# Moving the first gate, value and last-block transfers from the gate-matrix phase into the expert phase, and adding a warming matmul to the shared attention steps

A Trainium2 kernel in raw Bass, reviewed for correctness before it was run.

## The reference

~~~python
import math
import jax, jax.numpy as jnp
from jax import lax
import numpy as np
D_MODEL = 1024
BATCH = 1
SEQ = 128
DEPTH = 2
DEC_BATCH = 1
DEC_SEQ = 512
PAST_LEN = 128
GRID_W = 64
EPS = 1e-6
ML_HEADS = 4
ML_DIM = 64
ML_WIDTH = ML_HEADS * ML_DIM
ML_CHUNK = 128
CM_GROUPS = 4
CM_DIM = 64
CM_WIDTH = CM_GROUPS * CM_DIM
CM_CHUNK = 128
MLA_HEADS = 8
MLA_NOPE = 64
MLA_ROPE = 32
MLA_V = 64
MLA_Q_RANK = 256
MLA_KV_RANK = 256
MLA_WIDTH = MLA_HEADS * MLA_V
MLA_QBLOCK = 128
ROPE_AXIS = MLA_ROPE // 2
ROPE_THETA = 10000.0
MIX_WIDTH = ML_WIDTH + CM_WIDTH + MLA_WIDTH
IN_SPLITS = (ML_WIDTH, ML_WIDTH, ML_WIDTH, ML_WIDTH, ML_HEADS, ML_HEADS, ML_HEADS, ML_HEADS, CM_WIDTH, CM_WIDTH, MLA_Q_RANK, MLA_KV_RANK, MLA_ROPE)
IN_COLS = 4 * ML_WIDTH + 4 * ML_HEADS + 2 * CM_WIDTH + MLA_Q_RANK + MLA_KV_RANK + MLA_ROPE
PEER_HEADS = 8
PEER_NKEYS = 128
PEER_EXPERTS = PEER_NKEYS * PEER_NKEYS
PEER_DKEY = 256
PEER_TOPK = 16
PEER_TOKBLOCK = 128
kernel_name = 'hybrid_mlstm_sgu_mla_peer_diffusion_step'
def rmsnorm(x, g):
    xf = x.astype(jnp.float32)
    y = xf * lax.rsqrt(jnp.mean(xf * xf, axis=-1, keepdims=True) + EPS)
    return (y * g.astype(jnp.float32)).astype(x.dtype)
def split_cols(proj):
    out = []
    off = 0
    for w in IN_SPLITS:
        out.append(proj[..., off:off + w])
        off += w
    return out
def mlstm_chunkwise(q, k, v, i_pre, f_pre, C0, n0, m0):
    B, T, H, Dh = q.shape
    L = ML_CHUNK
    nc = T // L
    f32 = jnp.float32
    def to_chunks(a):
        return a.astype(f32).reshape(B, nc, L, H, Dh).transpose(1, 0, 3, 2, 4)
    def gates_to_chunks(a):
        return a.astype(f32).reshape(B, nc, L, H).transpose(1, 0, 3, 2)
    qc = to_chunks(q)
    kc = to_chunks(k) * (Dh ** -0.5)
    vc = to_chunks(v)
    ic = gates_to_chunks(i_pre)
    lfc = jax.nn.log_sigmoid(gates_to_chunks(f_pre))
    causal = jnp.tril(jnp.ones((L, L), dtype=bool))
    def step(carry, xs):
        C, n, m = carry
        qb, kb, vb, ib, lfb = xs
        b = jnp.cumsum(lfb, axis=-1)
        d = jnp.where(causal, b[..., :, None] - b[..., None, :] + ib[..., None, :], -jnp.inf)
        m_inter = b + m[..., None]
        m_t = jnp.maximum(m_inter, d.max(-1))
        w_intra = jnp.exp(d - m_t[..., None])
        w_inter = jnp.exp(m_inter - m_t)
        sw = jnp.einsum('bhtd,bhsd->bhts', qb, kb) * w_intra
        num = jnp.einsum('bhts,bhse->bhte', sw, vb) + w_inter[..., None] * jnp.einsum('bhtd,bhde->bhte', qb, C)
        den = sw.sum(-1) + w_inter * jnp.einsum('bhtd,bhd->bht', qb, n)
        h = num / jnp.maximum(jnp.abs(den), jnp.exp(-m_t))[..., None]
        b_end = b[..., -1]
        log_w = b_end[..., None] - b + ib
        m_new = jnp.maximum(b_end + m, log_w.max(-1))
        w_k = jnp.exp(log_w - m_new[..., None])
        decay = jnp.exp(b_end + m - m_new)
        C_new = decay[..., None, None] * C + jnp.einsum('bhs,bhsd,bhse->bhde', w_k, kb, vb)
        n_new = decay[..., None] * n + jnp.einsum('bhs,bhsd->bhd', w_k, kb)
        return (C_new, n_new, m_new), h
    (C, n, m), h = lax.scan(step, (C0.astype(f32), n0.astype(f32), m0.astype(f32)), (qc, kc, vc, ic, lfc))
    h = h.transpose(1, 0, 3, 2, 4).reshape(B, T, H, Dh)
    return h.astype(q.dtype), C, n, m
def chunk_spatial_gating(u, v, norm_g, ws, bs):
    B, T, _ = v.shape
    nc = T // CM_CHUNK
    vn = rmsnorm(v, norm_g).reshape(B, nc, CM_CHUNK, CM_GROUPS, CM_DIM)
    mixed = jnp.einsum('gts,bnsgd->bntgd', ws, vn) + bs.T[None, None, :, :, None]
    return u * mixed.reshape(B, T, CM_WIDTH)
def axial_angles(rows):
    row = jnp.repeat(jnp.arange(rows, dtype=jnp.float32), GRID_W)
    col = jnp.tile(jnp.arange(GRID_W, dtype=jnp.float32), rows)
    freqs = ROPE_THETA ** (-jnp.arange(0, ROPE_AXIS, 2, dtype=jnp.float32) / ROPE_AXIS)
    return row[:, None] * freqs, col[:, None] * freqs
def rotate(x, ang):
    ang = ang.reshape((ang.shape[0],) + (1,) * (x.ndim - 3) + (ang.shape[-1],))
    cos = jnp.cos(ang).astype(x.dtype)
    sin = jnp.sin(ang).astype(x.dtype)
    x1, x2 = jnp.split(x, 2, axis=-1)
    return jnp.concatenate([x1 * cos - x2 * sin, x2 * cos + x1 * sin], axis=-1)
def axial_rope(x, angles):
    ang_r, ang_c = angles
    return jnp.concatenate([rotate(x[..., :ROPE_AXIS], ang_r), rotate(x[..., ROPE_AXIS:], ang_c)], axis=-1)
def mla_kv(ckv_n, w_ukv):
    B, S, _ = ckv_n.shape
    kv = (ckv_n @ w_ukv).reshape(B, S, MLA_HEADS, MLA_NOPE + MLA_V)
    return kv[..., :MLA_NOPE], kv[..., MLA_NOPE:]
def mla_attention(q_nope, q_rope, k_nope, k_rope, v):
    B, Tq, H, _ = q_nope.shape
    nb = Tq // MLA_QBLOCK
    scale = (MLA_NOPE + MLA_ROPE) ** -0.5
    def blocks(a):
        return a.reshape((B, nb, MLA_QBLOCK) + a.shape[2:]).swapaxes(0, 1)
    def one(args):
        qn, qr = args
        s = jnp.einsum('bqhd,bkhd->bhqk', qn, k_nope) + jnp.einsum('bqhd,bkd->bhqk', qr, k_rope)
        p = jax.nn.softmax(s.astype(jnp.float32) * scale, axis=-1).astype(v.dtype)
        return jnp.einsum('bhqk,bkhd->bqhd', p, v)
    out = lax.map(one, (blocks(q_nope), blocks(q_rope)))
    return out.swapaxes(0, 1).reshape(B, Tq, H * MLA_V)
def peer_layer(h, w_q, subkeys, u_tab, v_tab):
    B, T, D = h.shape
    xb = h.reshape(-1, PEER_TOKBLOCK, D)
    half = PEER_DKEY // 2
    def one(xt):
        q = (xt @ w_q).reshape(PEER_TOKBLOCK, PEER_HEADS, 2, half)
        s1 = jnp.einsum('thd,kd->thk', q[:, :, 0], subkeys[0])
        s2 = jnp.einsum('thd,kd->thk', q[:, :, 1], subkeys[1])
        v1, i1 = lax.top_k(s1, PEER_TOPK)
        v2, i2 = lax.top_k(s2, PEER_TOPK)
        cand = (v1[..., :, None] + v2[..., None, :]).reshape(PEER_TOKBLOCK, PEER_HEADS, PEER_TOPK * PEER_TOPK)
        cidx = (i1[..., :, None] * PEER_NKEYS + i2[..., None, :]).reshape(PEER_TOKBLOCK, PEER_HEADS, PEER_TOPK * PEER_TOPK)
        sc, pos = lax.top_k(cand, PEER_TOPK)
        eidx = jnp.take_along_axis(cidx, pos, axis=-1)
        g = jax.nn.softmax(sc.astype(jnp.float32), axis=-1).astype(xt.dtype)
        act = jax.nn.gelu(jnp.einsum('thkd,td->thk', jnp.take(u_tab, eidx, axis=0), xt))
        return jnp.einsum('thk,thkd->td', g * act, jnp.take(v_tab, eidx, axis=0))
    return lax.map(one, xb).reshape(B, T, D)
def trunk_layer(x, cvec, p, ml_state, ctx_cache, angles):
    B, T, _ = x.shape
    mod = (jax.nn.silu(cvec) @ p['ada_w'] + p['ada_b'])[:, None, :]
    sh1, sc1, g1, sh2, sc2, g2 = jnp.split(mod, 6, axis=-1)
    h = rmsnorm(x, p['norm1_g']) * (1 + sc1) + sh1
    (mq, mk, mv, mo, i_f, f_f, i_b, f_b, cu, cv, cq, ckv, kr) = split_cols(h @ p['w_in'])
    def hd(a):
        return a.reshape(B, T, ML_HEADS, ML_DIM)
    def rev(a):
        return jnp.flip(a, axis=1)
    gb = p['mlstm_gate_b']
    C0, n0, m0 = ml_state
    qh, kh, vh = hd(mq), hd(mk), hd(mv)
    hf, Cf, nf, mf = mlstm_chunkwise(qh, kh, vh, i_f + gb[0:4], f_f + gb[4:8], C0[:, 0], n0[:, 0], m0[:, 0])
    hb, Cb, nb_, mb = mlstm_chunkwise(rev(qh), rev(kh), rev(vh), rev(i_b + gb[8:12]), rev(f_b + gb[12:16]), C0[:, 1], n0[:, 1], m0[:, 1])
    ml_out = jax.nn.sigmoid(mo) * (hf + rev(hb)).reshape(B, T, ML_WIDTH)
    new_ml = (jnp.stack([Cf, Cb], axis=1), jnp.stack([nf, nb_], axis=1), jnp.stack([mf, mb], axis=1))
    cm_out = chunk_spatial_gating(cu, cv, p['cm_norm_g'], p['cm_ws'], p['cm_b'])
    q = (rmsnorm(cq, p['mla_q_norm_g']) @ p['mla_w_uq']).reshape(B, T, MLA_HEADS, MLA_NOPE + MLA_ROPE)
    q_nope, q_rope = q[..., :MLA_NOPE], q[..., MLA_NOPE:]
    ckv_n = rmsnorm(ckv, p['mla_kv_norm_g'])
    k_nope, vals = mla_kv(ckv_n, p['mla_w_ukv'])
    k_rope = kr
    if angles is not None:
        q_rope = axial_rope(q_rope, angles)
        k_rope = axial_rope(kr, angles)
    if ctx_cache is not None:
        ctx_ckv, ctx_kr = ctx_cache
        ck_nope, c_vals = mla_kv(ctx_ckv, p['mla_w_ukv'])
        k_nope = jnp.concatenate([ck_nope, k_nope], axis=1)
        vals = jnp.concatenate([c_vals, vals], axis=1)
        k_rope = jnp.concatenate([ctx_kr, k_rope], axis=1)
    att = mla_attention(q_nope, q_rope, k_nope, k_rope, vals)
    mix = jnp.concatenate([ml_out, cm_out, att], axis=-1) @ p['w_out']
    x = x + g1 * mix
    h2 = rmsnorm(x, p['norm2_g']) * (1 + sc2) + sh2
    x = x + g2 * peer_layer(h2, p['peer_w_q'], p['peer_subkeys'], p['peer_u'], p['peer_v'])
    return x, (ckv_n, kr), new_ml
def setup_inputs(seed: int = 0) -> dict:
    key = jax.random.key(seed)
    ks = jax.random.split(key, 40)
    f32 = jnp.float32
    def nrm(k, shape, s):
        return jax.random.normal(k, shape, f32) * s
    def gain(k, shape):
        return 1.0 + 0.05 * jax.random.normal(k, shape, f32)
    gk = jax.random.split(ks[30], 4)
    mlstm_gate_b = jnp.concatenate([
        nrm(gk[0], (DEPTH, ML_HEADS), 0.1), 3.0 + nrm(gk[1], (DEPTH, ML_HEADS), 0.1),
        nrm(gk[2], (DEPTH, ML_HEADS), 0.1), 3.0 + nrm(gk[3], (DEPTH, ML_HEADS), 0.1)], axis=-1)
    return {
        'x_prompt': nrm(ks[0], (BATCH, SEQ, D_MODEL), 1.0),
        'x_sample': nrm(ks[1], (DEC_BATCH, DEC_SEQ, D_MODEL), 1.0),
        'c': nrm(ks[2], (DEC_BATCH, D_MODEL), 1.0),
        'cache_mla_ckv': nrm(ks[3], (DEC_BATCH, DEPTH, PAST_LEN, MLA_KV_RANK), 1.0),
        'cache_mla_krope': nrm(ks[4], (DEC_BATCH, DEPTH, PAST_LEN, MLA_ROPE), 1.0),
        'state_mlstm_C': nrm(ks[5], (DEC_BATCH, DEPTH, 2, ML_HEADS, ML_DIM, ML_DIM), 0.1),
        'state_mlstm_n': nrm(ks[6], (DEC_BATCH, DEPTH, 2, ML_HEADS, ML_DIM), 0.1),
        'state_mlstm_m': nrm(ks[7], (DEC_BATCH, DEPTH, 2, ML_HEADS), 0.5),
        'c_ctx': nrm(ks[8], (D_MODEL,), 1.0),
        'norm1_g': gain(ks[9], (DEPTH, D_MODEL)),
        'ada_w': nrm(ks[10], (DEPTH, D_MODEL, 6 * D_MODEL), 0.5 * D_MODEL ** -0.5),
        'ada_b': nrm(ks[11], (DEPTH, 6 * D_MODEL), 0.02),
        'w_in': nrm(ks[12], (DEPTH, D_MODEL, IN_COLS), D_MODEL ** -0.5),
        'mlstm_gate_b': mlstm_gate_b,
        'cm_norm_g': gain(ks[13], (DEPTH, CM_WIDTH)),
        'cm_ws': nrm(ks[14], (DEPTH, CM_GROUPS, CM_CHUNK, CM_CHUNK), CM_CHUNK ** -0.5),
        'cm_b': nrm(ks[15], (DEPTH, CM_GROUPS, CM_CHUNK), 0.02),
        'mla_q_norm_g': gain(ks[16], (DEPTH, MLA_Q_RANK)),
        'mla_w_uq': nrm(ks[17], (DEPTH, MLA_Q_RANK, MLA_HEADS * (MLA_NOPE + MLA_ROPE)), MLA_Q_RANK ** -0.5),
        'mla_kv_norm_g': gain(ks[18], (DEPTH, MLA_KV_RANK)),
        'mla_w_ukv': nrm(ks[19], (DEPTH, MLA_KV_RANK, MLA_HEADS * (MLA_NOPE + MLA_V)), MLA_KV_RANK ** -0.5),
        'w_out': nrm(ks[20], (DEPTH, MIX_WIDTH, D_MODEL), MIX_WIDTH ** -0.5),
        'norm2_g': gain(ks[21], (DEPTH, D_MODEL)),
        'peer_w_q': nrm(ks[22], (DEPTH, D_MODEL, PEER_HEADS * PEER_DKEY), D_MODEL ** -0.5),
        'peer_subkeys': nrm(ks[23], (DEPTH, 2, PEER_NKEYS, PEER_DKEY // 2), (PEER_DKEY // 2) ** -0.5),
        'peer_u': nrm(ks[24], (DEPTH, PEER_EXPERTS, D_MODEL), D_MODEL ** -0.5),
        'peer_v': nrm(ks[25], (DEPTH, PEER_EXPERTS, D_MODEL), PEER_HEADS ** -0.5),
        'final_g': gain(ks[26], (D_MODEL,)),
    }
def reference(x_prompt, x_sample, c, cache_mla_ckv, cache_mla_krope, state_mlstm_C, state_mlstm_n, state_mlstm_m,
              c_ctx, norm1_g, ada_w, ada_b, w_in, mlstm_gate_b, cm_norm_g, cm_ws, cm_b, mla_q_norm_g, mla_w_uq,
              mla_kv_norm_g, mla_w_ukv, w_out, norm2_g, peer_w_q, peer_subkeys, peer_u, peer_v, final_g):
    def layer_params(l):
        return {'norm1_g': norm1_g[l], 'ada_w': ada_w[l], 'ada_b': ada_b[l], 'w_in': w_in[l],
                'mlstm_gate_b': mlstm_gate_b[l], 'cm_norm_g': cm_norm_g[l], 'cm_ws': cm_ws[l], 'cm_b': cm_b[l],
                'mla_q_norm_g': mla_q_norm_g[l], 'mla_w_uq': mla_w_uq[l], 'mla_kv_norm_g': mla_kv_norm_g[l],
                'mla_w_ukv': mla_w_ukv[l], 'w_out': w_out[l], 'norm2_g': norm2_g[l], 'peer_w_q': peer_w_q[l],
                'peer_subkeys': peer_subkeys[l], 'peer_u': peer_u[l], 'peer_v': peer_v[l]}
    b0 = x_prompt.shape[0]
    zero_state = (jnp.zeros((b0, 2, ML_HEADS, ML_DIM, ML_DIM), jnp.float32),
                  jnp.zeros((b0, 2, ML_HEADS, ML_DIM), jnp.float32),
                  jnp.zeros((b0, 2, ML_HEADS), jnp.float32))
    xc = x_prompt
    ckvs, krs, Cs, ns, ms = [], [], [], [], []
    for l in range(DEPTH):
        xc, (ckv_l, kr_l), (C_l, n_l, m_l) = trunk_layer(xc, c_ctx[None, :], layer_params(l), zero_state, None, None)
        ckvs.append(ckv_l)
        krs.append(kr_l)
        Cs.append(C_l)
        ns.append(n_l)
        ms.append(m_l)
    y_prompt = rmsnorm(xc, final_g)
    rows = x_sample.shape[1] // GRID_W
    angles = axial_angles(rows)
    xs = x_sample
    for l in range(DEPTH):
        state_l = (state_mlstm_C[:, l], state_mlstm_n[:, l], state_mlstm_m[:, l])
        xs, _, _ = trunk_layer(xs, c, layer_params(l), state_l, (cache_mla_ckv[:, l], cache_mla_krope[:, l]), angles)
    y_sample = rmsnorm(xs, final_g)
    return (y_prompt, y_sample, jnp.stack(ckvs, axis=1), jnp.stack(krs, axis=1), jnp.stack(Cs, axis=1),
            jnp.stack(ns, axis=1), jnp.stack(ms, axis=1))
_drawn_inputs = setup_inputs
def setup_inputs(seed=0):
    import zlib
    import numpy as np
    out = dict(_drawn_inputs(seed))
    spreads = {}
    factors = {'cache_mla_ckv': 2.971,
     'cache_mla_krope': 5.37,
     'state_mlstm_C': 4.49,
     'state_mlstm_n': 3.262,
     'state_mlstm_m': 6.268,
     'cm_norm_g': 2.676,
     'cm_b': 5.486,
     'mla_q_norm_g': 8.0}
    for name, (base, spread) in spreads.items():
        noise = np.random.default_rng([zlib.crc32(name.encode()), seed]).standard_normal(out[name].shape)
        drawn = base * np.exp(spread * noise) if base else spread * noise
        out[name] = __import__('jax').numpy.asarray(drawn.astype(out[name].dtype))
    for name, factor in factors.items():
        out[name] = (out[name] * factor).astype(out[name].dtype)
    return out
~~~

## The kernel before

This version passed the check below.

Parts that the change does not touch are left out, as marked.

~~~python
import math
from contextlib import ExitStack
import numpy as np
import concourse.bass as bass
from concourse import mybir
F32 = mybir.dt.float32
F32R = mybir.dt.float32r
BF16 = mybir.dt.bfloat16
U32 = mybir.dt.uint32
ALU = mybir.AluOpType
ACT = mybir.ActivationFunctionType
AX = mybir.AxisListType
P = 128
D = 1024
KD = D // P
DEPTH = 2
NT = 5
T = NT * P
NS = 4
EPS = 1e-6
H = 4
HD = 64
AH = 8
ROPE = 32
QK = HD + ROPE
KT = NT + 1
SCALE = float(QK) ** -0.5
RH = 8
TOP = 16
SLOTS = RH * TOP
NKEYS = 128
STAIRS = ((0, 1, 16, 0), (1, 3, 8, 16), (4, 4, 4, 40), (8, 8, 1, 56))
NCAND = 64
MASKED = -1e30
ROWS = 36
GB = 64
HOTS = 4
HALF = T // 2
GT = 2
TG = GT * P
TD = T - TG
NB = TD // GB
RING = 8
ROWS_AT = 5
PER = 4
BODY = 8
BODIES = NKEYS // BODY
EXPERTS = NKEYS * NKEYS
PASSES = ((0, 0), (0, 1), (1, 0))
MK, MV, MO, CU, CV, CQ, CKV = range(7)
CMQ, CSMALL = 7, 8
R_A, R_WK, R_WIN, R_EM = range(4)
def col(ap, n):
    return ap.unsqueeze(len(ap.shape)).to_broadcast(list(ap.shape) + [n])
class Counts:
# ... lines 56 to 59 left out
    def sem(self, name):
        if self.cleared:
            return self.cleared.pop()
        s = self.nc.alloc_semaphore(name)
# ... lines 64 to 72 left out
def build_program(nc, a, o):
    K = Counts(nc)
    ctx = ExitStack()
    def sb(name, shape, dt=F32, stack=ctx):
        return stack.enter_context(nc.sbuf_tensor(name, shape, dt))
# ... lines 78 to 87 left out
    ps = ctx.enter_context(nc.psum_tensor("ps", [P, 8, 512], F32))
    g_dram = nc.dram_tensor("g_dram", [2, 2, D], F32, kind="Internal").ap()
    c_dram = nc.dram_tensor("c_dram", [2, D], F32, kind="Internal").ap()
    gates_dram = nc.dram_tensor("gates_dram", [NB, P, NKEYS * GB], F32, kind="Internal").ap()
    def normalise(act, dve, pe, which, n, first=lambda: None, between=lambda t: None):
        sh, sc = 2 * which, 2 * which + 1
        xn, places = n["x_n"], n["places"]
        if act is not None:
            def high(t):
                act.wait_ge(n["ta"], t + 1)
                act.wait_ge(n["td"], t + 1)
                act.activation(n["hi"](t), n["whole"](t), ACT.Copy).then_inc(n["hs"], 1)
            act.activation(rstd[:, 0:NT], ss[:, 0:NT], ACT.Sqrt, bias=eps_col[:, 0:1], scale=1.0 / D).then_inc(n["rt"], 1)
            first()
# ... lines 102 to 112 left out
        if dve is not None:
# ... lines 114 to 121 left out
            def low(t):
                dve.wait_ge(n["hs"], t + 1)
                dve.tensor_tensor(n["lo"](t), n["whole"](t), n["hi"](t), ALU.subtract).then_inc(n["ls"], 1)
            scaled(0)
            for t in range(NT):
# ... lines 127 to 142 left out
        if pe is not None:
            for t in range(NT):
# ... lines 145 to 151 left out
                ins.then_inc(n["tp"], 1)
    def squares(act, sem, done, t, junk):
        act.activation(junk, x[:, t, :], ACT.Square, accum_out=ss[:, t:t + 1]).then_inc(sem, 1)
        act.wait_ge(sem, done + 1)
    PARTS = 6 * KD
    LOW_W = [7 + 5 * i for i in range(7)]
    MOD_SLOTS = 3
# ... lines 159 to 268 left out
    FIRST = (0, 1, 2, 4, 8, 12, 2 * KD)
# ... lines 270 to 333 left out
    def project(l):
        def done(c):
            return NT * (c + 1) if c < CMQ else NT * CMQ + 4 * (c - CMQ + 1)
        with nc.Block() as block:
# ... lines 338 to 396 left out
            def _(act):
                def high_w(c):
                    if c >= 1:
                        act.wait_ge(w_slot[c % 2], 16 * ((c + 1) // 2))
                    if c >= 2:
                        act.wait_ge(proj_psum, done(c - 2))
                        act.wait_ge(w_split, c - 1)
                    act.activation(w_hi[:, c % 2, :, :], w_raw[c % 2], ACT.Copy).then_inc(w_high, 1)
# ... lines 405 to 539 left out
    STEPS = 2 * NT
    STATES = 2 * (NT - 1)
    AHEAD = 3
    SHARED = 2 * (STEPS - AHEAD) + 1
    def mix_and_retrieve(l):
        units = [(h, t) for h in range(AH) for t in range(NT)]
        UNITS = len(units)
# ... lines 547 to 556 left out
        def score_bank(n):
            return 0 if n <= SHARED else (0, 6)[(n - SHARED) % 2]
        def out_bank(n):
            return 4 if n < SHARED else 4 + n % 2
        with nc.Block() as block:
            @block.sync
            def _(sp):
# ... lines 564 to 566 left out
                loads = [(normg[:, :, :], a["normg"][l].partition_broadcast(P)), (m0[:, :], a["m0"][l]), (sel8[:, :, :], a["sel8"]),
                         (maskb[:, :, :], a["maskb"]), (ident_b[:, :], a["ident_b"]), (wsT[:, :, :], a["wsT"][l]), (cmb[:, :], a["cmb"][l]),
                         (cn[:, :, 1, :, :], a["cn0"][l]),
                         (ckvT[:, :, P:2 * P], a["cacheT"][l]), (krT[HD:QK, P:2 * P], a["kr_cacheT"][l])]
# ... lines 571 to 608 left out
            def _(pe):
# ... lines 610 to 615 left out
                for _ in range(5):
                    pe.matmul(ps[:, 0, :], ident[:, :], proj_a[:, 0, :, :].rearrange("p a b -> p (a b)"), start=True, stop=True)
                for t in range(NT):
                    pe.wait_ge(normed, t + 1)
# ... lines 620 to 627 left out
                for t in range(NT):
                    for g in range(H):
                        ins = pe.matmul(gating(t)[:, g * HD:(g + 1) * HD], wsT[:, g, :],
                                        pj(t, CV)[:, g * HD:(g + 1) * HD], start=True, stop=True)
                ins.then_inc(sgu_psum, 1)
                pe.wait_ge(c_load, 48)
# ... lines 634 to 651 left out
                for r in range(8):
                    ins = pe.matmul(ps[:, 5, r * NT:(r + 1) * NT], sel8[:, r, :], r_dec[:, :], start=True, stop=True)
                ins.then_inc(cols_psum, 1)
                for h in range(ROWS_AT, AH):
# ... lines 656 to 658 left out
                def lead(n):
                    s, d, t = place_of(n)
                    span = slice(t * P, (t + 1) * P)
                    if n >= 1:
                        pe.wait_ge(sw_ready, n)
                    pe.matmul(ps[:, 5, :], ident_b[:, :], maskb[:, d, :], start=True, stop=False)
                    for m in range(H):
                        h = (m % 2) * 2 + m // 2
                        ins = pe.matmul(ps[:, 5, m * P:(m + 1) * P], sel8[:, d * H + h, :], r_u[:, span], start=False, stop=(m == H - 1))
                    ins.then_inc(w_psum, 1)
                def middle(n):
                    s, d, t = place_of(n)
                    span = slice(t * P, (t + 1) * P)
                    pe.wait_ge(w_exp, n + 1)
                    for m in range(H):
                        hp, hh = m // 2, m % 2
                        part = slice(hp * HD, (hp + 1) * HD)
                        ins = pe.matmul(ps[:, 5, m * P:(m + 1) * P], mkT[part, hh, span], mqT[part, hh, span],
                                        start=True, stop=True)
                        if m == 1:
                            ins.then_inc(upper_rows, 1)
                            pe.wait_ge(upper_rows, 2 * n + 1)
                    ins.then_inc(st_psum, 1)
                def back(n):
                    s, d, t = place_of(n)
                    span = slice(t * P, (t + 1) * P)
                    pe.wait_ge(sw_ready, n + 1)
                    if n >= 1:
# ... lines 687 to 690 left out
                    for m in range(H):
                        hp, hh = m // 2, m % 2
                        h = hh * 2 + hp
                        pe.matmul(ps[:, 6, h * (HD + 1):(h + 1) * (HD + 1)], swT[:, d, m * P:(m + 1) * P],
                                  v1[:, t, h, :], start=True, stop=True)
                    if s < NT - 1:
                        for m in range(H):
# ... lines 698 to 700 left out
                            pe.matmul(ps[hp * HD:(hp + 1) * HD, 6, at:at + HD + 1],
                                      kw[:, d, h * HD:(h + 1) * HD], v1[:, t, h, :], start=True, stop=True)
                    for m in range(H):
                        hp, hh = m // 2, m % 2
                        h = hh * 2 + hp
                        part = slice(hp * HD, (hp + 1) * HD)
                        ins = pe.matmul(ps[:, 7, h * (HD + 1):(h + 1) * (HD + 1)], mqT[part, hh, span],
                                        cn[part, d, s, hh, :], start=True, stop=True)
                        if m == 1:
                            ins.then_inc(upper_rows, 1)
# ... lines 711 to 729 left out
                def scores(n):
                    h, t = units[n]
                    lo, hi, _ = keys(t)
                    b = score_bank(n)
                    if n >= 1:
                        pe.wait_ge(p_ready, n if n <= SHARED else n - 1)
                    if n == SHARED + 1:
                        pe.wait_ge(nd_taken, STEPS)
                    q = qT[0:QK, h, t * P:(t + 1) * P]
                    mid = min(hi, lo + 512)
                    ins = pe.matmul(ps[:, b, 0:mid - lo], q, kT[0:QK, h, lo:mid], start=True, stop=True)
                    if hi > mid:
                        ins = pe.matmul(ps[:, b + 1, 0:hi - mid], q, kT[0:QK, h, mid:hi], start=True, stop=True)
                    ins.then_inc(s_psum, 1)
                def filler():
                    for _ in range(2):
                        pe.matmul(ps[:, 2, :], ident_b[:, :], maskb[:, 0, :], start=True, stop=True)
                def turn(n):
                    h, t = units[n]
                    if n >= 1:
                        pe.wait_ge(pt_taken, n)
                    if n < SHARED:
                        filler()
                    pe.wait_ge(p_ready, n + 1)
                    for i in range(len(keys(t)[2])):
                        ins = pe.transpose(ps[:, 2 + i // 4, (i % 4) * P:(i % 4 + 1) * P], prob[:, n % 2, i * P:(i + 1) * P], ident[:, :])
                    ins.then_inc(pt_psum, 1)
                def attend(n):
                    h, t = units[n]
                    pe.wait_ge(pt_taken, n + 1)
                    if n >= 1:
                        pe.wait_ge(o_taken, n if n <= SHARED else n - 1)
                    tiles = keys(t)[2]
                    for i, kt in enumerate(tiles):
                        ins = pe.matmul(ps[:, out_bank(n), 0:HD], probT[:, n % 2, i * P:(i + 1) * P], val[:, kt, h * HD:(h + 1) * HD],
                                        start=(i == 0), stop=(i == len(tiles) - 1))
                    ins.then_inc(o_psum, 1)
                lead(0)
                key_products(0)
                key_products(1)
                middle(0)
                key_products(2)
                key_products(3)
                back(0)
                lead(1)
                pe.wait_ge(k_act, AH // 2)
                pe.wait_ge(kr_ready, 1)
                pe.wait_ge(q_turned, AH // 2)
                value_products(0)
                value_products(1)
                middle(1)
                scores(0)
                value_products(2)
                value_products(3)
                back(1)
                lead(2)
                value_products(4)
                value_products(5)
                middle(2)
                pe.wait_ge(v_dve, KT)
                turn(0)
                scores(1)
                back(2)
                lead(3)
                attend(0)
                for n in range(1, SHARED):
                    turn(n)
                    scores(n + 1)
# ... lines 798 to 804 left out
                    attend(n)
                for n in range(SHARED, UNITS):
                    if n + 1 < UNITS:
                        scores(n + 1)
                    turn(n)
                    if n > SHARED:
                        attend(n - 1)
                attend(UNITS - 1)
# ... lines 813 to 865 left out
                def key_scores(j):
# ... lines 867 to 870 left out
                    for t in range(NT):
                        b = 2 * (j % 2) + t // 4
                        ins = pe.matmul(ps[:, b, (t % 4) * P:(t % 4 + 1) * P], pqT[:, j % 2, t * P:(t + 1) * P],
                                        skT[:, j % 2, :], start=True, stop=True)
                    ins.then_inc(sc_psum, 1)
                for n in range(16):
# ... lines 877 to 913 left out
            def _(act):
# ... lines 915 to 956 left out
                def exponentials(n):
                    h, t = units[n]
                    lo, hi, _ = keys(t)
                    act.wait_ge(max_ready, n + 1)
                    if n >= 2:
                        act.wait_ge(pt_psum, n - 1)
                    b = score_bank(n)
                    act.activation(prob[:, n % 2, 0:hi - lo],
                                   ps[:, b:b + 2, :].rearrange("p a b -> p (a b)")[:, 0:hi - lo], ACT.Exp,
                                   bias=amax[:, n % 4, 1:2], scale=SCALE, accum_out=amax[:, n % 4, 2:3]).then_inc(p_ready, 1)
                weights(0)
                for g in range(AH // 2):
                    b = 2 * (g % 2)
                    act.wait_ge(k_psum, g + 1)
                    for i in range(2):
                        part = slice(i * HD, (i + 1) * HD)
                        act.activation(kT[0:HD, 2 * g + i, 0:512], ps[part, b, :], ACT.Copy)
                        ins = act.activation(kT[0:HD, 2 * g + i, 512:768], ps[part, b + 1, 0:256], ACT.Copy)
# ... lines 975 to 1120 left out
            def _(dve):
# ... lines 1122 to 1280 left out
                finish(0)
                for n in range(1, SHARED):
                    turned(n)
                    maxima(n + 1)
# ... lines 1285 to 1290 left out
                dve.wait_ge(sig_done, 1)
                for n in range(SHARED, UNITS):
                    if n + 1 < UNITS:
                        maxima(n + 1)
                    turned(n)
                    if n > SHARED:
                        finish(n - 1)
                    t = (n - SHARED - 2) // 2
                    if 0 <= t < NT and n % 2 == 1:
                        link(dve.tensor_tensor(mixed[:, t, 0:256], mixed[:, t, 0:256], bwd[:, t, :], ALU.add))
# ... lines 1301 to 1308 left out
                def mixed_in(n):
                    c, t = out_order[n]
                    span = slice(c * 256, (c + 1) * 256)
                    dve.wait_ge(y_psum, n + 1)
                    link(dve.tensor_tensor(y_gated[:, n % 2, :], ps[:, 4 + n % 4, 0:256], gate1[:, (0 if t == 0 else 1), span], ALU.mult))
# ... lines 1314 to 1459 left out
    cand_ready = K.sem("cand_ready")
    pairs_done = K.sem("pairs_done")
    pool_chain = K.sem("pool_chain")
    topf_ready = K.sem("topf_ready")
    gate_sums = K.sem("gate_sums")
    shares_psum = K.sem("shares_psum")
    hot_ready = K.sem("hot_ready")
    hot_times = K.sem("hot_times")
    picked = K.sem("picked")
    rows_psum = K.sem("rows_psum")
    rows_back = K.sem("rows_back")
    e_load = K.sem("e_load")
    u_in = [K.sem(f"u_in{i}") for i in range(4)]
    row_in = [K.sem(f"row_in{i}") for i in range(RING)]
    staged = K.sem("staged")
    hots_ready = K.sem("hots_ready")
    hots_pool = K.sem("hots_pool")
    hots_act = K.sem("hots_act")
    far = K.sem("far")
    pool_quads = K.sem("pool_quads")
    hots_used = K.sem("hots_used")
    gm_taken = K.sem("gm_taken")
    gm_stored = [K.sem(f"gm_stored{i}") for i in range(2)]
    g_own = K.sem("g_own")
    g_part = K.sem("g_part")
    def gather(pool, n):
        table, m = ("u_rows", n) if n < GT * SLOTS else ("v_rows", n - GT * SLOTS)
        pool.indirect_dma_start(picked_rows[:, n % RING, :], None, a[table],
                                bass.IndirectOffsetOnAxis(ap=chosen[:, m % GT, m // GT:m // GT + 1], axis=0)
                                ).then_inc(row_in[n % RING], 16)
    def gate_matrices(l):
        quads = GB // 4
        turns = NB // 2
        with nc.Block() as block:
            @block.sync
            def _(sp):
                for j in range(4):
                    sp.dma_start(u_raw[:, j, :, :], a["u"][l, j]).then_inc(u_in[j], 16)
                def store(i, b):
                    sp.wait_ge(gm_taken, i * (2 * quads) + (b + 1) * quads + 8)
                    if b == 1 and isinstance(i, int):
                        sp.wait_ge(gm_stored[0], 16 * turns + 16)
                        sp.wait_ge(staged, turns + 1)
                        for q in range(2):
                            blocks = slice(4 * q, 4 * q + 4)
                            sp.dma_start(gt[:, q, 0:NB - 1, :, :].rearrange("p b k t -> p b (k t)"),
                                         gates_dram[0:NB - 1, :, 4 * q * GB:4 * (q + 1) * GB].rearrange("b p n -> p b n")
                                         ).then_inc(g_in[q], 16)
                            sp.dma_start(gt[:, q, NB - 1, :, :], gmat[:, 0, blocks, :]).then_inc(g_own, 16)
                        sp.dma_start(v_first[:, :], a["v"][l, 0]).then_inc(v_in[0], 16)
                        for (lo, hi), done in (((32, 80), g_part), ((0, 32), gm_stored[1]), ((80, NKEYS), gm_stored[1])):
                            sp.dma_start(gates_dram[NB - 1, :, lo * GB:hi * GB],
                                         gmat[:, 0, lo:hi, :].rearrange("p a b -> p (a b)")).then_inc(done, 16)
                        return
                    sp.dma_start(gates_dram[i * 2 + b], gmat[:, 1 - b, :, :].rearrange("p a b -> p (a b)")).then_inc(gm_stored[b], 16)
                with sp.Fori(0, turns - 1) as i:
                    store(i, 0)
                    store(i, 1)
                store(turns - 1, 0)
                store(turns - 1, 1)
            @block.vector
            def _(dve):
                dve.wait_ge(e_load, 16)
                dve.sem_inc(staged, 1)
                with dve.Fori(0, turns) as i:
                    dve.tensor_copy(stage[:, :, :], slots[:, :, bass.ds(i * (2 * GB), 2 * GB)]).then_inc(staged, 1)
                    dve.wait_ge(staged, i + 2)
                    for q in range(2 * quads):
                        s = q % HOTS
                        dve.wait_ge(hots_used, i * (2 * quads) + q + 1)
                        for r in range(4):
                            n = q * 4 + r
                            if r == 0:
                                dve.tensor_scalar(hot2[:, s, r, :], iota[:, :], stage[:, 1, n:n + 1], None, ALU.is_equal)
                            ins = dve.tensor_scalar(hot1[:, s, r, :], iota[:, :], stage[:, 0, n:n + 1], stage[:, 2, n:n + 1],
                                                    ALU.is_equal, ALU.mult)
                        ins.then_inc(hots_ready, 1)
                    dve.wait_ge(hots_ready, i * (2 * quads) + 2 * quads)
                    dve.wait_ge(hots_pool, i * (2 * quads) + 2 * quads)
                    dve.wait_ge(hots_act, i * (2 * quads) + 2 * quads)
            @block.gpsimd
            def _(pool):
                for s in mixer_sems:
                    pool.sem_clear(s)
                pool.wait_ge(e_load, 16)
                with pool.Fori(0, turns) as i:
                    pool.wait_ge(staged, i + 2)
                    for q in range(2 * quads):
                        pool.wait_ge(hots_used, i * (2 * quads) + q + 1)
# ... lines 1549 to 1556 left out
            def _(pe):
                pe.sem_inc(hots_used, HOTS)
                with pe.Fori(0, turns) as i:
                    for q in range(2 * quads):
                        s = q % HOTS
# ... lines 1562 to 1565 left out
                        for r in range(4):
                            ins = pe.matmul(ps[:, q % 8, r * P:(r + 1) * P], hot2[:, s, r, :], hot1[:, s, r, :], start=True, stop=True)
                        ins.then_inc(hots_used, 1)
                pe.wait_ge(gm_taken, turns * 2 * quads + 1)
                for _ in range(4):
                    pe.matmul(ps[:, 0, :], hot2[:, 0, 0, :], hot1[:, 0, :, :].rearrange("p a b -> p (a b)"), start=True, stop=True)
            @block.scalar
            def _(act):
                act.sem_inc(gm_taken, 8)
                act.sem_inc(gm_stored[0], 16)
                act.sem_inc(gm_stored[1], 16)
                act.wait_ge(e_load, 16)
                with act.Fori(0, turns) as i:
                    def gather(n):
                        b, q = n // quads, n % quads
                        if q == 0:
                            act.wait_ge(gm_stored[b], i * 16 + 16)
                        act.wait_ge(hots_used, i * (2 * quads) + n + 1 + HOTS)
                        act.activation(gmat[:, 1 - b, :, q * 4:(q + 1) * 4], ps[:, n % 8, :].rearrange("p (t k) -> p k t", t=4),
                                       ACT.Copy).then_inc(gm_taken, 1)
                    act.wait_ge(staged, i + 2)
                    for q in range(2 * quads):
                        row = hot2[:, q % HOTS, 3, :]
# ... lines 1589 to 1596 left out
    K.cleared = list(mixer_sems)
    v_in = [K.sem(f"v_in{i}") for i in range(4)]
    g_in = [K.sem(f"g_in{i}") for i in range(2)]
    u_high = K.sem("u_high")
    u_split = K.sem("u_split")
# ... lines 1602 to 1617 left out
    w_first = K.sem("w_first")
    late_sems = u_in + row_in + gm_stored + [g_load] + [
        s for s in mixer_sems if s not in K.cleared] + K.sems[K.sems.index(gm_stored[1]) + 1:]
    early_sems = [s for s in K.sems if s not in late_sems and s not in mixer_sems]
    rested_sems = [s for s in late_sems if s not in row_in and s is not g_load]
    DOT_BODIES = BODIES // 2
    DOTS = GT * SLOTS
    def v_raw(b):
        return v_first[:, :] if b % 4 == 0 else v_rest[:, b % 4 - 1, :]
    def experts(l):
        with nc.Block() as block:
            @block.sync
            def _(sp):
                def load_u(g, b):
                    sp.wait_ge(u_split, g * BODY + b - 3)
                    sp.dma_start(u_raw[:, b % 4, :, :], a["u"][l, g * BODY + b]).then_inc(u_in[b % 4], 16)
                def load_v(g, b):
                    if b >= 4 or not isinstance(g, int):
                        sp.wait_ge(v_split, g * BODY + b - 3)
                    sp.dma_start(v_raw(b), a["v"][l, g * BODY + b]).then_inc(v_in[b % 4], 16)
                def load_g(g, q):
                    sp.wait_ge(gated, g * BODY + 4 * q - 4)
                    sp.dma_start(gt[:, q % 2, :, :, :].rearrange("p b k t -> p b (k t)"),
                                 gates_dram[:, :, bass.ds((g * BODY + 4 * q) * GB, 4 * GB)].rearrange("b p n -> p b n")
                                 ).then_inc(g_in[q % 2], 16)
                def body(g, last=False):
                    for b in range(BODY):
                        if not last or b < 4:
                            load_u(g, b + 4)
                            load_v(g, b + 4)
                        if b % 4 == 3 and not last:
                            load_g(g, 2 + b // 4)
                sp.wait_ge(g_part, 16)
                for b in range(1, 4):
                    load_v(0, b)
                sp.wait_ge(gm_stored[1], 16 * (NB // 2) + 32)
                with sp.Fori(0, BODIES - 1) as i:
                    body(i)
                body(BODIES - 1, last=True)
                sp.wait_ge(hid_psum, NKEYS + 2)
                sp.dma_start(w_raw[0], a["w_first"][l]).then_inc(w_first, 16)
                sp.wait_ge(w_first, 16)
            @block.tensor
            def _(pe):
                pe.sem_inc(hid_psum, 2)
                pe.sem_inc(out_psum, 4)
                def hidden(g, b):
                    pe.wait_ge(u_split, g * BODY + b + 1)
                    if not isinstance(g, int) or g * BODY + b >= 2:
                        pe.wait_ge(a_ready, g * BODY + b - 1)
                    for k in range(KD):
                        for n, (wl, hl) in enumerate(PASSES):
                            ins = pe.matmul(ps[:, b % 2, 0:TD], (u_hi, u_lo)[wl][:, b % 2, k, :], (hd_hi, hd_lo)[hl][:, k, :],
                                            start=(k == 0 and n == 0), stop=(k == KD - 1 and n == 2))
                    ins.then_inc(hid_psum, 1)
                def outputs(g, b, first=False, last=False):
                    pe.wait_ge(v_split, g * BODY + b + 1)
                    pe.wait_ge(a_ready, g * BODY + b + 1)
                    for t in range(NT - GT):
                        for n, (al, vl) in enumerate(PASSES):
                            for half in range(2):
                                ins = pe.matmul(ps[:, 2 + 2 * t + half, :], (a_hi, a_lo)[al][:, b % 4, t * P:(t + 1) * P],
                                                (v_hi, v_lo)[vl][:, b % 2, half * 512:(half + 1) * 512],
                                                start=(first and n == 0), stop=(last and n == 2))
                        if last:
                            ins.then_inc(out_tile, 1)
# ... lines 1684 to 1690 left out
                for k in range(KD):
                    pe.matmul(ps[:, 7, 0:TD], hd_hi[:, 0, 0:P], hd_hi[:, k, :], start=True, stop=True)
                hidden(0, 0)
                hidden(0, 1)
                body(0, first=True)
                with pe.Fori(1, BODIES - 1) as i:
                    body(i)
                body(BODIES - 1, last=True)
            @block.scalar
            def _(act):
# ... lines 1701 to 1704 left out
                def high_v(g, b):
                    act.wait_ge(v_in[b % 4], g * 32 + b // 4 * 16 + 16)
                    act.wait_ge(out_psum, g * BODY + b + 3)
                    act.activation(v_hi[:, b % 2, :], v_raw(b), ACT.Copy).then_inc(v_high, 1)
# ... lines 1709 to 1724 left out
                with act.Fori(DOT_BODIES, BODIES - 1) as i:
                    body(i)
                body(BODIES - 1, last=True)
                act.activation(rstd[:, 14:15], one_col[:, :], ACT.Sqrt)
                for t in range(NT):
                    act.wait_ge(x_done, t + 1)
                    squares(act, f_squares, t, t, picked_rows[:, 2 + t, :])
            @block.gpsimd
            def _(pool):
                for n in range(PER, RING):
                    gather(pool, n)
                for j in range(NKEYS):
                    for n in range(RING + PER * j, min(RING + PER * (j + 1), 2 * DOTS)):
                        pool.wait_ge(row_used, n - RING + 1)
                        gather(pool, n)
                    for s in early_sems[2 * j:2 * j + 2]:
                        pool.sem_clear(s)
                pool.wait_ge(row_used, 2 * DOTS)
                for s in row_in:
                    pool.wait_ge(s, 16 * (2 * DOTS // RING))
                for s in row_in:
                    pool.dma_reset(range(s.num, s.num + 1))
                    pool.sem_clear(s)
                pool.wait_ge(x_done, 1)
                pool.sem_clear(g_load)
            @block.vector
            def _(dve):
                link = chain_of(dve, f_chain)
                def low_u(g, b):
                    dve.wait_ge(u_high, g * BODY + b + 1)
                    dve.tensor_tensor(u_lo[:, b % 2, :, :], u_raw[:, b % 4, :, :], u_hi[:, b % 2, :, :],
                                      ALU.subtract).then_inc(u_split, 1)
                low_u(0, 0)
                low_u(0, 1)
                dve.wait_ge(g_own, 32)
                def gate(g, b):
                    dve.wait_ge(g_in[b // 4], g * 16 + 16)
                    dve.wait_ge(hid_act, g * BODY + b + 1)
                    at = ps[:, b % 2, 0:TD].rearrange("p (b t) -> p b t", t=GB)
                    dve.tensor_tensor(at, at, gt[:, b // 4, :, b % 4, :], ALU.mult).then_inc(gated, 1)
                def low_a(g, b):
                    dve.wait_ge(a_high, g * BODY + b + 1)
                    dve.tensor_tensor(a_lo[:, b % 4, :], ps[:, b % 2, 0:TD], a_hi[:, b % 4, :], ALU.subtract).then_inc(a_ready, 1)
                def low_v(g, b):
                    dve.wait_ge(v_high, g * BODY + b + 1)
                    dve.tensor_tensor(v_lo[:, b % 2, :], v_raw(b), v_hi[:, b % 2, :], ALU.subtract).then_inc(v_split, 1)
                def dot(g, m):
                    row = picked_rows[:, m % RING, :]
                    dve.wait_ge(row_in[m % RING], g * (16 * BODY * PER // RING) + m // RING * 16 + 16)
                    dve.tensor_tensor_reduce(row, row, h2rows[:, m % GT, :], 1.0, 0.0, ALU.mult, ALU.add,
                                             dots_now[:, m % GT, m // GT:m // GT + 1]).then_inc(row_used, 1)
                def weigh(g, m):
                    row, to = picked_rows[:, m % RING, :], y[:, m % GT, :]
                    dve.wait_ge(row_in[m % RING], g * (16 * BODY * PER // RING) + m // RING * 16 + 16)
                    dve.wait_ge(row_used, g * (BODY * PER) + m - GT + 1)
                    dve.scalar_tensor_tensor(to, row, dots_now[:, m % GT, m // GT:m // GT + 1], to, ALU.mult, ALU.add).then_inc(row_used, 1)
                def body(g, picked_row, last=False):
                    for b in range(BODY):
                        gate(g, b)
                        picked_row(g, PER * b)
                        if not last or b < BODY - 2:
                            low_u(g, b + 2)
                        low_a(g, b)
                        picked_row(g, PER * b + 1)
                        picked_row(g, PER * b + 2)
                        low_v(g, b)
                        picked_row(g, PER * b + 3)
                each = BODY * PER // GT
                with dve.Fori(0, DOT_BODIES) as i:
# ... lines 1794 to 1796 left out
                    dve.wait_ge(dots_done, i + 1)
                dve.wait_ge(gm_stored[1], 16 * (NB // 2) + 32)
                link(dve.memset(y[:, :, :], 0.0))
                dve.wait_ge(dots_act, 1)
# ... lines 1801 to 1808 left out
                weights(BODIES - DOT_BODIES - 1)
                body(BODIES - 1, weigh, last=True)
                dve.wait_ge(row_used, 2 * DOTS)
                dve.wait_ge(g_load, 16)
# ... lines 1813 to 1826 left out
    f_load = nc.alloc_semaphore("f_load")
    f_sq = nc.alloc_semaphore("f_sq")
    f_norm = nc.alloc_semaphore("f_norm")
    f_out = nc.alloc_semaphore("f_out")
# ... lines 1831 to 1850 left out
ROPE_SWAP = np.r_[8:16, 0:8, 24:32, 16:24]
def constants():
    f = np.float32
    eye = np.eye(P, dtype=f)
    s, t = np.arange(P)[:, None], np.arange(P)[None, :]
    maskb = np.stack([np.where(s <= t, 0.0, MASKED), np.where(s >= t, 0.0, MASKED)], axis=1).astype(f)
    sel8 = np.zeros((ROWS, 8, P), f)
    for d in range(2):
# ... lines 1859 to 1868 left out
    return {
        "ident": eye, "units2": np.stack([NKEYS * eye, eye], axis=1).astype(bf16), "ident_b": eye.astype(bf16), "maskb": np.tile(maskb, (1, 1, H)).astype(bf16), "sel8": sel8, "cos_sin": cos_sin,
        "iota": np.tile(np.arange(NKEYS, dtype=f), (P, 1)),
    }
def blocks(w, width):
    n, d, c = w.shape
    return np.ascontiguousarray(w.reshape(n, d // P, P, c // width, width).transpose(0, 3, 2, 1, 4))
# ... lines 1876 to 1879 left out
def lay_out(x_prompt, x_sample, c, cache_mla_ckv, cache_mla_krope, state_mlstm_C, state_mlstm_n, state_mlstm_m,
# ... lines 1881 to 1883 left out
    L = DEPTH
# ... lines 1885 to 1904 left out
    return {
# ... lines 1906 to 1909 left out
        "ada_bT": modulation_order(ada_b.reshape(L, 6, KD, P)).transpose(0, 3, 1, 2),
        "w_in": blocks(np.concatenate([mk, mv, mo, cu, cv, cq, ckv, mq, w_small], axis=-1), 256),
        "w_first": np.roll(blocks(mk, 256)[:, 0], -1, axis=0),
        "gate_b": gate_b, "m0": m0, "cn0": cn0,
        "wsT": cm_ws.transpose(0, 3, 1, 2), "cmb": cm_b.transpose(0, 2, 1),
# ... lines 1915 to 1918 left out
        "wuk": halves(ukv[..., :HD]), "wuv": halves(ukv[..., HD:]),
        "w_out": blocks(w_out, 256), "wq": blocks(peer_w_q, 128),
        "skT": peer_subkeys.transpose(0, 3, 1, 2),
        "u": peer_u.reshape(L, NKEYS, NKEYS, KD, P).transpose(0, 1, 4, 3, 2),
        "v": peer_v.reshape(L, NKEYS, NKEYS, D),
        "u_rows": peer_u.reshape(L * EXPERTS, D),
        "v_rows": peer_v.reshape(L * EXPERTS, D),
# ... lines 1926 to 1929 left out
OUTPUTS = {"y": (T, D), "ckv": (DEPTH, P, 256), "kr": (DEPTH, ROPE, P), "cn": (DEPTH, P, 2, 2, HD + 1),
           "m": (DEPTH, ROWS, 1)}
def kernel(**inputs):
# ... lines 1933 to 1936 left out
    a = {k[3:]: nc.dram_tensor(k, v.shape, mybir.dt.from_np(v.dtype), kind="ExternalInput").ap() for k, v in arrays.items()}
    o = {k: nc.dram_tensor(f"out_{k}", v, F32, kind="ExternalOutput").ap() for k, v in OUTPUTS.items()}
# ... lines 1939 to 1947 left out
~~~

## The change

The gate-matrix block should end sooner, so the sync engine now issues only the first gate group's loads there. The first value row, the second gate group and the write-back of the last gate block move to the head of the expert block, where they overlap the first hidden products. The vector engine correspondingly waits for the first group's on-chip copy at the start and for the second group's only at the fifth expert of a body. In attention, one extra matmul per shared step keeps the tensor engine busy before the output products.

~~~diff
--- before.py
+++ after.py
@@ -758,8 +758,10 @@
                     h, t = units[n]
                     pe.wait_ge(pt_taken, n + 1)
                     if n >= 1:
                         pe.wait_ge(o_taken, n if n <= SHARED else n - 1)
+                    if n < SHARED:
+                        pe.matmul(ps[:, out_bank(n), :], ident_b[:, :], maskb[:, 0, :], start=True, stop=True)
                     tiles = keys(t)[2]
                     for i, kt in enumerate(tiles):
                         ins = pe.matmul(ps[:, out_bank(n), 0:HD], probT[:, n % 2, i * P:(i + 1) * P], val[:, kt, h * HD:(h + 1) * HD],
                                         start=(i == 0), stop=(i == len(tiles) - 1))
@@ -1486,8 +1488,13 @@
         table, m = ("u_rows", n) if n < GT * SLOTS else ("v_rows", n - GT * SLOTS)
         pool.indirect_dma_start(picked_rows[:, n % RING, :], None, a[table],
                                 bass.IndirectOffsetOnAxis(ap=chosen[:, m % GT, m // GT:m // GT + 1], axis=0)
                                 ).then_inc(row_in[n % RING], 16)
+    def first_gates(sp, q):
+        sp.dma_start(gt[:, q, 0:NB - 1, :, :].rearrange("p b k t -> p b (k t)"),
+                     gates_dram[0:NB - 1, :, 4 * q * GB:4 * (q + 1) * GB].rearrange("b p n -> p b n")
+                     ).then_inc(g_in[q], 16)
+        sp.dma_start(gt[:, q, NB - 1, :, :], gmat[:, 0, 4 * q:4 * q + 4, :]).then_inc(g_own, 16)
     def gate_matrices(l):
         quads = GB // 4
         turns = NB // 2
         with nc.Block() as block:
@@ -1498,19 +1505,9 @@
                 def store(i, b):
                     sp.wait_ge(gm_taken, i * (2 * quads) + (b + 1) * quads + 8)
                     if b == 1 and isinstance(i, int):
                         sp.wait_ge(gm_stored[0], 16 * turns + 16)
-                        sp.wait_ge(staged, turns + 1)
-                        for q in range(2):
-                            blocks = slice(4 * q, 4 * q + 4)
-                            sp.dma_start(gt[:, q, 0:NB - 1, :, :].rearrange("p b k t -> p b (k t)"),
-                                         gates_dram[0:NB - 1, :, 4 * q * GB:4 * (q + 1) * GB].rearrange("b p n -> p b n")
-                                         ).then_inc(g_in[q], 16)
-                            sp.dma_start(gt[:, q, NB - 1, :, :], gmat[:, 0, blocks, :]).then_inc(g_own, 16)
-                        sp.dma_start(v_first[:, :], a["v"][l, 0]).then_inc(v_in[0], 16)
-                        for (lo, hi), done in (((32, 80), g_part), ((0, 32), gm_stored[1]), ((80, NKEYS), gm_stored[1])):
-                            sp.dma_start(gates_dram[NB - 1, :, lo * GB:hi * GB],
-                                         gmat[:, 0, lo:hi, :].rearrange("p a b -> p (a b)")).then_inc(done, 16)
+                        first_gates(sp, 0)
                         return
                     sp.dma_start(gates_dram[i * 2 + b], gmat[:, 1 - b, :, :].rearrange("p a b -> p (a b)")).then_inc(gm_stored[b], 16)
                 with sp.Fori(0, turns - 1) as i:
                     store(i, 0)
@@ -1646,11 +1643,18 @@
                             load_u(g, b + 4)
                             load_v(g, b + 4)
                         if b % 4 == 3 and not last:
                             load_g(g, 2 + b // 4)
+                def last_gates(lo, hi):
+                    return sp.dma_start(gates_dram[NB - 1, :, lo * GB:hi * GB], gmat[:, 0, lo:hi, :].rearrange("p a b -> p (a b)"))
+                load_v(0, 0)
+                last_gates(32, 80).then_inc(g_part, 16)
+                first_gates(sp, 1)
                 sp.wait_ge(g_part, 16)
                 for b in range(1, 4):
                     load_v(0, b)
+                last_gates(0, 32).then_inc(gm_stored[1], 16)
+                last_gates(80, NKEYS).then_inc(gm_stored[1], 16)
                 sp.wait_ge(gm_stored[1], 16 * (NB // 2) + 32)
                 with sp.Fori(0, BODIES - 1) as i:
                     body(i)
                 body(BODIES - 1, last=True)
@@ -1755,11 +1759,13 @@
                     dve.tensor_tensor(u_lo[:, b % 2, :, :], u_raw[:, b % 4, :, :], u_hi[:, b % 2, :, :],
                                       ALU.subtract).then_inc(u_split, 1)
                 low_u(0, 0)
                 low_u(0, 1)
-                dve.wait_ge(g_own, 32)
+                dve.wait_ge(g_own, 16)
                 def gate(g, b):
                     dve.wait_ge(g_in[b // 4], g * 16 + 16)
+                    if b == 4:
+                        dve.wait_ge(g_own, 32)
                     dve.wait_ge(hid_act, g * BODY + b + 1)
                     at = ps[:, b % 2, 0:TD].rearrange("p (b t) -> p b t", t=GB)
                     dve.tensor_tensor(at, at, gt[:, b // 4, :, b % 4, :], ALU.mult).then_inc(gated, 1)
                 def low_a(g, b):
~~~

## The check

The check is the build for the chip, then a run in the instruction-level simulator with its race detector on. The run must end, and the outputs must be finite and agree with the reference within bounds. The ways it can end:

A. it passes
B. a data race: two accesses to the same memory (SBUF, PSUM or DRAM) that nothing orders, a PSUM bank conflict among them
C. a semaphore race: a wait that different increments can meet, or an increment or clear that is not ordered with a wait and can change what the wait sees
D. deadlock or hang: instructions wait on each other for ever, whether the build finds the cycle, the simulator stops, or the run times out
E. NaN or inf turns up in an output or on the way
F. wrong values: finite, but they differ from the reference by more than the check allows
G. a read of memory that was never written or still holds another tile's data, or an access out of bounds
H. the build refuses the kernel: no space, an operand or instruction that the hardware rules do not allow, or a check of the builder such as low-precision accumulation
I. the chip stops the program with an error

## The review, before the run

**Attention filler.** For `n < SHARED` (15), `out_bank(n)` is 4. The new matmul writes all 512 columns of that bank, and the first real product follows with `start=(i == 0)`.
- The vector engine's read of the previous output is covered by `pe.wait_ge(o_taken, n ...)`, which stands before the filler.
- The visible mLSTM work uses banks 5, 6 and 7, scores use 0 and 1, and `turn` uses 2 and 3. `pe.wait_ge(v_dve, KT)` precedes `attend(0)`.
- `maskb` holds finite values and was already read by the filler in `turn(n)` for the same `n`. This is safe.

**Dropped `staged` wait.** The sync engine still waits for `gm_taken` at 2·32+32+8 = 104.
- The scalar engine reaches that count only after its own `act.wait_ge(staged, i + 2)` in the last turn. The last copy out of `slots` is therefore ordered before the `gt` load.
- The pool's clears of the recycled semaphores should reach sync through `hots_pool`, the tensor engine, `hots_used` and `gm_taken`. The tensor engine's waits there are left out, but it reads the pool's hot rows.

**DRAM gates.** `first_gates` reads blocks 0 to 4.
- The even blocks are covered by `gm_stored[0] >= 64` (16 seeded plus three stores).
- The odd blocks are covered by the scalar engine's `gm_stored[1] >= 48` before it refills `gmat[:, 0]`, and then by `gm_taken`.
- The late stores touch only block `NB - 1`.

**Reuse of `gmat`.** `v_rest` is 12 KiB, the size of blocks 32 to 80, and its loads still follow `sp.wait_ge(g_part, 16)`.
- The memset of `y` still waits for `gm_stored[1]` at 80: 16 seeded, 32 from two stores, 32 from the two final parts.
- The second group's read of blocks 4 to 8 ends before that memset, because the bodies ahead of it wait for `g_own` 32.

**Reuse of `gt`.** `load_g` into half 1 waits for `gated`, which follows the `g_own` 32 wait at `b == 4`. Half 0 is likewise behind the opening wait, provided that wait means what it should.

**Deadlock and clears.** Nothing ahead of `first_gates(sp, 1)` waits for the vector engine. `g_own` and `g_part` lie after `gm_stored[1]` in `K.sems`, so the pool does not clear them early.

**`g_own`, the least trusted place.** Two transfers increment it by 16 each: the copy of blocks 0–3, issued at the end of `gate_matrices`, and the copy of blocks 4–7, issued near the start of `experts`.
- Before, the only wait was for 32, the full sum, so the order of arrival did not matter.
- Now `dve.wait_ge(g_own, 16)` must mean that the first copy has landed. The second copy is issued by sync with no wait on `g_own` and none on the vector engine. Between the two copies sync waits for nothing that the first copy's completion feeds.
- The block boundary orders engines, but the code treats DMAs as still in flight across it, as the waits on `g_in` and `g_own` in the next block show.
- The Trainium skill, page "DMA: Bandwidth & Descriptors", says that completion is not first-in first-out per issuing engine. It also says that two DMAs in flight on one semaphore can fill each other's count. So 16 can be met by the second copy, or by parts of both, and `gate(0, 0)` could read `gt[:, 0, NB - 1]` too early.
- Elsewhere the visible kernel avoids this with one semaphore per slot (`u_in`, `v_in`, `g_in`, `row_in`) and a separate `g_part` for the part waited on early. `g_own` breaks that discipline.

In simulated time the first copy very likely lands first, so values would probably be right. What would stop the run is the detector's complaint about the ambiguous wait. It would stay silent only if it treats transfers from one issuing engine as ordered.

Chances: A 0.26, B 0.08, C 0.59, D 0.02, E 0.01, F 0.01, G 0.01, H 0.01, I 0.01.

Forecast: C

## The result

The version failed with a semaphore race.

~~~text
SemaphoreRace: DVE (I-13418) waits for semaphore $244 g_own >= 16, which can be met by SP (I-8386) (incremented it to 16) and also by SP (I-9569) (incremented it to 32): on hardware the wait may pass after either.
~~~

## The repair

A later version passed the same check. Against the failing version:

~~~diff
--- before.py
+++ after.py
@@ -1476,30 +1476,30 @@
     staged = K.sem("staged")
     hots_ready = K.sem("hots_ready")
     hots_pool = K.sem("hots_pool")
     hots_act = K.sem("hots_act")
     far = K.sem("far")
     pool_quads = K.sem("pool_quads")
     hots_used = K.sem("hots_used")
     gm_taken = K.sem("gm_taken")
     gm_stored = [K.sem(f"gm_stored{i}") for i in range(2)]
-    g_own = K.sem("g_own")
+    g_own = [K.sem(f"g_own{i}") for i in range(2)]
     g_part = K.sem("g_part")
     def gather(pool, n):
         table, m = ("u_rows", n) if n < GT * SLOTS else ("v_rows", n - GT * SLOTS)
         pool.indirect_dma_start(picked_rows[:, n % RING, :], None, a[table],
                                 bass.IndirectOffsetOnAxis(ap=chosen[:, m % GT, m // GT:m // GT + 1], axis=0)
                                 ).then_inc(row_in[n % RING], 16)
     def first_gates(sp, q):
         sp.dma_start(gt[:, q, 0:NB - 1, :, :].rearrange("p b k t -> p b (k t)"),
                      gates_dram[0:NB - 1, :, 4 * q * GB:4 * (q + 1) * GB].rearrange("b p n -> p b n")
                      ).then_inc(g_in[q], 16)
-        sp.dma_start(gt[:, q, NB - 1, :, :], gmat[:, 0, 4 * q:4 * q + 4, :]).then_inc(g_own, 16)
+        sp.dma_start(gt[:, q, NB - 1, :, :], gmat[:, 0, 4 * q:4 * q + 4, :]).then_inc(g_own[q], 16)
     def gate_matrices(l):
         quads = GB // 4
         turns = NB // 2
         with nc.Block() as block:
             @block.sync
             def _(sp):
                 for j in range(4):
                     sp.dma_start(u_raw[:, j, :, :], a["u"][l, j]).then_inc(u_in[j], 16)
                 def store(i, b):
@@ -1754,23 +1754,23 @@
             @block.vector
             def _(dve):
                 link = chain_of(dve, f_chain)
                 def low_u(g, b):
                     dve.wait_ge(u_high, g * BODY + b + 1)
                     dve.tensor_tensor(u_lo[:, b % 2, :, :], u_raw[:, b % 4, :, :], u_hi[:, b % 2, :, :],
                                       ALU.subtract).then_inc(u_split, 1)
                 low_u(0, 0)
                 low_u(0, 1)
-                dve.wait_ge(g_own, 16)
+                dve.wait_ge(g_own[0], 16)
                 def gate(g, b):
                     dve.wait_ge(g_in[b // 4], g * 16 + 16)
                     if b == 4:
-                        dve.wait_ge(g_own, 32)
+                        dve.wait_ge(g_own[1], 16)
                     dve.wait_ge(hid_act, g * BODY + b + 1)
                     at = ps[:, b % 2, 0:TD].rearrange("p (b t) -> p b t", t=GB)
                     dve.tensor_tensor(at, at, gt[:, b // 4, :, b % 4, :], ALU.mult).then_inc(gated, 1)
                 def low_a(g, b):
                     dve.wait_ge(a_high, g * BODY + b + 1)
                     dve.tensor_tensor(a_lo[:, b % 4, :], ps[:, b % 2, 0:TD], a_hi[:, b % 4, :], ALU.subtract).then_inc(a_ready, 1)
                 def low_v(g, b):
                     dve.wait_ge(v_high, g * BODY + b + 1)
                     dve.tensor_tensor(v_lo[:, b % 2, :], v_raw(b), v_hi[:, b % 2, :], ALU.subtract).then_inc(v_split, 1)
~~~

## Why

**The fault.** After the change, one semaphore reports two copies, and one of its waits asks for only the first. `first_gates` ends each call with `sp.dma_start(gt[:, q, NB - 1, :, :], gmat[:, 0, 4 * q:4 * q + 4, :]).then_inc(g_own, 16)`. The call `first_gates(sp, 0)` ends the sync work of `gate_matrices`. The call `first_gates(sp, 1)` stands near the head of the sync work of `experts`. The vector engine then runs `dve.wait_ge(g_own, 16)` before its first gate.

**The arithmetic.**
- The first copy adds 16 and the second adds 16 more.
- In the simulated order the totals were 16 and then 32, and the message gives both: "incremented it to 16" and "incremented it to 32". By position and total, I-8386 is the copy for `q` = 0 and I-9569 the copy for `q` = 1.
- A wait for 16 is satisfied by either copy alone, or by a mixture of parts of both. It therefore does not establish that the `q` = 0 copy has landed.
- Between the two copies the visible sync code issues `load_v(0, 0)`, `last_gates(32, 80)` and the DRAM part of the second group. `load_v(0, 0)` takes no wait, because `b` is below 4 and `g` is an integer. Nothing there waits for `g_own`, and the vector engine's wait does not hold sync back.

The version before issued the same two increments but waited only for `dve.wait_ge(g_own, 32)`. That is the full sum, so either order of arrival gave the same meaning. Splitting the wait into 16 and 32 without splitting the semaphore made the race. Moving the second copy into the later block did not by itself make it.

The wait for 32 under `if b == 4:` is not the one named. It remains a full-sum wait.

**The repair.** All of its lines serve one purpose.
- `g_own = [K.sem(f"g_own{i}") for i in range(2)]` makes two semaphores.
- `.then_inc(g_own[q], 16)` gives each copy its own.
- `dve.wait_ge(g_own[0], 16)` and `dve.wait_ge(g_own[1], 16)` each wait for the full count of one copy.

Within a layer each wait now has a single incrementer in the visible code, so the number 16 names one transfer. This cures the fault: the read of `gt[:, 0, NB - 1]` is now ordered after its own copy. The wait at `b == 4` repeats in later bodies and stays satisfied there, since the pool's visible clears in `experts` take only `early_sems`, `row_in` and `g_load`. Both new semaphores enter `late_sems` through the slice of `K.sems` after `gm_stored[1]`.

The repair leaves the attention filler, the dropped `staged` wait, the moved value row and the moved last-block stores as they were. A later version containing the shown repair passed. The evidence therefore gives no sign of fault in those lines.

**Not settled.** No run shows wrong values in the failing version. The simulated totals are consistent with the first copy landing first. The code that clears `g_own` between layers is left out.

## On a chip

By the Trainium skill page "DMA: Bandwidth & Descriptors", two transfers in flight on one semaphore can fill each other's count, and stale reads from exactly that were observed on trn2, so `gate` could read old bytes of `gt[:, 0, NB - 1]`. From the code's shapes about 2.6 MiB of other transfers (512 KiB of value row, 1.5 MiB of stores, 640 KiB of gates) are queued between the two copies, so the harm looks unlikely in any one run but is not excluded. No chip run is shown.

## The review in hindsight

The review was right. The deciding step was to count the increments of `g_own` and set them against the new smaller wait: "Now `dve.wait_ge(g_own, 16)` must mean that the first copy has landed." It then looked for something on sync that would hold the second copy back and found none.

It also contrasted `g_own` with `u_in`, `v_in`, `g_in` and `row_in`, which have one semaphore per slot. That contrast is the form the repair took.

It left one question open, whether the detector "treats transfers from one issuing engine as ordered". The message answers it for this case: both increments came from SP, and the wait was still refused.

Two safe-lines rested on inferences. The pool's clears were argued to reach sync through tensor-engine waits that are left out. The sharing of memory between `v_rest` and `gmat` was argued from a matching size, while the allocations are among the lines left out. Neither affected the forecast.

## What to carry to other kernels

When one wait for a full sum is split into an early wait for part of it and a later wait for the rest, list every increment of that semaphore that can be in flight at the early wait. If two transfers feed it and nothing orders the issue of the second after the completion of the first, the partial count names neither transfer, even when one engine issued both. Give each transfer its own semaphore, as the repair did, and wait for its full 16.
